# A change to a kernel

A Trainium2 kernel in raw Bass. Each change is traced through the code before it is run; then its result is given, and at the end why.

## The inputs

From the reference program:

~~~python
D_MODEL = 2048
BATCH = 1
SEQ = 256
DEPTH = 1
DN_HEADS = 16
DN_DK = 128
DN_DV = 128
DN_CONV = 4
DN_CHUNK = 64
DN_QK = DN_HEADS * DN_DK
DN_V = DN_HEADS * DN_DV
DA_HEADS = 16
DA_HEAD_DIM = 64
DA_V_DIM = 2 * DA_HEAD_DIM
DA_QK = DA_HEADS * 2 * DA_HEAD_DIM
DA_V = DA_HEADS * DA_V_DIM
Q_BLOCK = 128
D_FF = -(-8 * D_MODEL // (3 * 256)) * 256
DEEPNORM_ALPHA = (2 * DEPTH) ** 0.25
DEEPNORM_BETA = (8 * DEPTH) ** -0.25
LN_EPS = 1e-5
RMS_EPS = 1e-6
IN_SIZES = (DN_QK, DN_QK, DN_V, DN_V, DN_HEADS, DN_HEADS, DA_QK, DA_QK, DA_V, D_MODEL, D_MODEL)
D_IN = sum(IN_SIZES)
kernel_name = 'hybrid_gdn_diffattn_alibi_deepnorm'
_drawn_inputs = setup_inputs
def setup_inputs(seed: int = 0) -> dict:
    key = jax.random.key(seed)
    ks = jax.random.split(key, 16)
    f32 = jnp.float32
    bounds = _partition_bounds()
    def dense(k, shape, fan_in, gain=1.0):
        return jax.random.normal(k, shape, f32) * (gain * fan_in ** -0.5)
    col_scale = np.ones((D_IN,), np.float32)
    col_scale[bounds[2]:bounds[3]] = DEEPNORM_BETA
    col_scale[bounds[8]:bounds[9]] = DEEPNORM_BETA
    x = jax.random.normal(ks[0], (BATCH, SEQ, D_MODEL), f32)
    w_in = dense(ks[1], (DEPTH, D_MODEL, D_IN), D_MODEL) * jnp.asarray(col_scale)
    conv_w = dense(ks[2], (DEPTH, DN_CONV, 2 * DN_QK + DN_V), DN_CONV)
    a_log = jnp.log(jax.random.uniform(ks[3], (DEPTH, DN_HEADS), f32, 1.0, 16.0))
    dt = jnp.exp(jax.random.uniform(ks[4], (DEPTH, DN_HEADS), f32, math.log(1e-3), math.log(1e-1)))
    dt_bias = dt + jnp.log(-jnp.expm1(-dt))
    dn_norm_w = 1.0 + 0.02 * jax.random.normal(ks[5], (DEPTH, DN_DV), f32)
    da_lambda = 0.1 * jax.random.normal(ks[6], (DEPTH, 4, DA_HEAD_DIM), f32)
    da_norm_w = 1.0 + 0.02 * jax.random.normal(ks[7], (DEPTH, DA_V_DIM), f32)
    w_branch_a = dense(ks[8], (DEPTH, DN_V, D_MODEL), DN_V, DEEPNORM_BETA)
    w_branch_b = dense(ks[9], (DEPTH, DA_V, D_MODEL), DA_V, DEEPNORM_BETA)
    w_out = dense(ks[10], (DEPTH, D_MODEL, D_MODEL), D_MODEL, DEEPNORM_BETA)
    ln_g = 1.0 + 0.02 * jax.random.normal(ks[11], (DEPTH, 2, D_MODEL), f32)
    ln_b = 0.02 * jax.random.normal(ks[12], (DEPTH, 2, D_MODEL), f32)
    w_gate = dense(ks[13], (DEPTH, D_MODEL, D_FF), D_MODEL, DEEPNORM_BETA)
    w_up = dense(ks[14], (DEPTH, D_MODEL, D_FF), D_MODEL, DEEPNORM_BETA)
    w_down = dense(ks[15], (DEPTH, D_FF, D_MODEL), D_FF, DEEPNORM_BETA)
    return {'x': x, 'w_in': w_in, 'conv_w': conv_w, 'a_log': a_log, 'dt_bias': dt_bias,
            'dn_norm_w': dn_norm_w, 'da_lambda': da_lambda, 'da_norm_w': da_norm_w,
            'w_branch_a': w_branch_a, 'w_branch_b': w_branch_b, 'w_out': w_out,
            'ln_g': ln_g, 'ln_b': ln_b, 'w_gate': w_gate, 'w_up': w_up, 'w_down': w_down}
def setup_inputs(seed=0):
    import zlib
    import numpy as np
    out = dict(_drawn_inputs(seed))
    spreads = {}
    factors = {'a_log': 3.048, 'dn_norm_w': 8.0, 'da_lambda': 3.354, 'da_norm_w': 8.0}
    for name, (base, spread) in spreads.items():
        noise = np.random.default_rng([zlib.crc32(name.encode()), seed]).standard_normal(out[name].shape)
        drawn = base * np.exp(spread * noise) if base else spread * noise
        out[name] = __import__('jax').numpy.asarray(drawn.astype(out[name].dtype))
    for name, factor in factors.items():
        out[name] = (out[name] * factor).astype(out[name].dtype)
    return out
~~~

## The kernel

This version passes the check below. Parts that the changes do not touch are left out, as marked.

~~~python
import math
from contextlib import ExitStack
import numpy as np
import concourse.bass as bass
from concourse import mybir
F32 = mybir.dt.float32
I32 = mybir.dt.int32
F32R = mybir.dt.float32r
ALU = mybir.AluOpType
ACT = mybir.ActivationFunctionType
X = mybir.AxisListType.X
P = 128
D = 2048
SEQ = 256
TOK = SEQ // P
KC = D // P
HEADS = 16
HB = 4
NB = HEADS // HB
CH = 64
# ... lines 21 to 23 left out
NG = 512
# ... lines 25 to 34 left out
ROUNDS = 5
# ... lines 36 to 50 left out
N_TILES = N_FFN + 2 * TPG * FG + 4 * (D_FF // P // TK)
LEVELS = 6
CONST = {}
_at = 0
for _n, _w in [("ident", P), ("after", P), ("same", P), ("upto", CH), ("eye", CH), ("incl", CH),
               ("pairs", CH), ("level", LEVELS * CH), ("negdist", 3 * P), ("slopes", HEADS)]:
    CONST[_n] = (_at, _at + _w)
    _at += _w
NCONST = _at
PARAM = {}
_at = 0
for _n, _w in [("conv", NB * 3 * HB * CONV), ("dnw", P), ("daw", P), ("dt", HEADS), ("alog", HEADS)]:
# ... lines 63 to 70 stand in the diff
    ctx = ExitStack()
    def sb(name, shape, dt=F32):
        return ctx.enter_context(nc.sbuf_tensor(name, shape, dt))
    def sem(name):
        return ctx.enter_context(nc.semaphore(name))
    with ctx:
        act_x = sb("act_x", [P, 2, KC, SEQ], F32R)
        act_a = sb("act_a", [P, 2, KC, SEQ], F32R)
        dn = ExitStack()
        def tmp(name, shape):
            return dn.enter_context(nc.sbuf_tensor(name, shape, F32))
        cT = tmp("cT", [P, 3, HB, SEQ])
        decm = tmp("decm", [P, 8, P])
        AT = tmp("AT", [P, 8, P])
        QKT = tmp("QKT", [P, 8, P])
        TTf = tmp("TTf", [P, 8, P])
        T = tmp("T", [P, 8, CH])
        Pm = tmp("Pm", [P, 8, CH])
        Tc = tmp("Tc", [P, 8, SB])
        TTc = tmp("TTc", [P, 8, SB])
        Pc = tmp("Pc", [P, 8, SB])
        masks = tmp("masks", [P, 7, SB])
        vr = tmp("vr", [P, 2, HB, P])
        ktail = tmp("ktail", [P, HB, P])
        vn = tmp("vn", [P, 2, HB, P])
# ... lines 96 to 101 stand in the diff
        y = gates[:, 0]
        lnp = gates[:, 1]
        raw = sb("raw", [P, RING, TK, NG])
        whi = sb("whi", [P, RING, TK, NG], F32R)
        wlo = sb("wlo", [P, RING, TK, NG], F32R)
        cst = sb("cst", [P, NCONST])
        par = sb("par", [P, NPARAM])
        scal = sb("scal", [P, NB, NSC])
        cur = sb("cur", [P, NSC])
        cw = sb("cw", [P, 3, HB, CONV])
        sm = sb("sm", [P, 72])
        dsm = sb("dsm", [P, NDS])
        half = sb("half", [P, 8])
        lam = sb("lam", [P, 2])
        g_all = sb("g_all", [P, TOK * HEADS])
        pz = sb("pz", [P, 4, TOK * HEADS])
        lnst = sb("lnst", [P, TOK, 4, 6])
        lnmv = sb("lnmv", [P, TOK, 2])
        hraw = sb("hraw", [P, TOK, NG])
        qT = sb("qT", [P, HB, SEQ])
        kT = sb("kT", [P, HB, SEQ])
        vda = sb("vda", [P, TOK, NG])
        pr = sb("pr", [P, 2, 3 * P])
        pT = sb("pT", [P, 3 * P])
        oh = sb("oh", [P, TOK, P])
        pg = [[ctx.enter_context(nc.psum_tensor(f"pg{a}{t}", [P, NG], F32)) for t in range(TOK)] for a in range(2)]
        B = [ctx.enter_context(nc.psum_tensor(f"B{i}", [P, NG], F32)) for i in range(4)]
        def c(name):
            a, b = CONST[name]
            return cst[:, a:b]
        def s_(name):
            a, b = SC[name]
            return cur[:, a:b]
        ident = c("ident")
        B4 = [b[:, :].rearrange("p (h d) -> p h d", h=HB) for b in B]
        B8 = [b[:, :].rearrange("p (h d) -> p h d", h=8) for b in B]
        C8 = [b[:, 0:8 * SB].rearrange("p (h d) -> p h d", h=8) for b in B]
        def bc(ap, n):
            return ap.unsqueeze(2).broadcast_to([P, ap.shape[1], n])
        def rep(ap, m):
            return ap.unsqueeze(1).broadcast_to([P, m, ap.shape[1]])
# ... lines 143 to 148 stand in the diff
            return buf[:, :, :, :].rearrange("p t h d -> p (t h) d")
        xt4 = [cT[:, 0], cT[:, 1], cT[:, 2], flat(units(vn)).rearrange("p (h s) -> p h s", h=HB)]
        xres = [b[:, :, :].rearrange("p h s -> p (h s)").rearrange("p (t n) -> p t n", t=TOK) for b in (qT, kT)]
        w_first = flat(AT[:, :, :])[:, 0:NG].rearrange("p (k c) -> p k c", c=2 * HEADS)
        w_ab2 = act_a[:, 0, 0:4, :].rearrange("p a b -> p (a b)").rearrange("p (k c) -> p k c", c=4 * HEADS)
        warm = flat(TTf[:, :, :])
        def xt(a, b):
            return xt4[a // 4][:, a % 4:a % 4 + b - a, :]
        vr8, vn8, od8 = units(vr), units(vn), units(od)
        zs8 = zs[:, :, :].rearrange("p t n -> p (t n)").rearrange("p (i d) -> p i d", d=P)
        def ring(r):
            return whi[:, r], wlo[:, r]
        def stay(i):
            return [flat(act_b[:, f, 4 * i:4 * i + 4, :]).rearrange("p (k n) -> p k n", k=TK) for f in range(2)]
# ... lines 163 to 189 left out
        counted = """pe_conv dve_conv act_silu dve_cw act_tap
            dve_rows pe_dt act_decay pe_ktok act_sqk dve_ktail pe_kk dve_at dve_t act_tt pe_p dve_p pe_t
            pe_p21 act_p21 pe_x21 act_x21 pe_v dve_v pe_kq dve_qk
# ... lines 193 to 196 left out
        N = {n: sem(n) for n in once + counted}
# ... lines 198 to 228 left out
        block = ctx.enter_context(nc.Block())
        @block.sync
        def _(sp):
# ... lines 232 to 244 left out
            sp.dma_start(w_first, w_ab.rearrange("p (k c) -> p k c", c=2 * HEADS)).then_inc(ab_full, 16)
            sp.dma_start(cst[:, :], consts).then_inc(const_full, 16)
            sp.dma_start(par[:, :], params).then_inc(const_full, 16)
            sp.dma_start(vda[:, 0, 0:4 * CH], lam_in).then_inc(const_full, 16)
# ... lines 249 to 261 left out
            sp.wait_ge(N["dve_oT2"], 1 + HEADS)
            for g in range(2):
                sp.dma_start(xres[g], xrow[g]).then_inc(xres_full[g], 16)
            for i in range(6):
# ... lines 266 to 268 left out
                if 1 <= i < 5:
                    a = slice((i - 1) * NG, i * NG)
# ... lines 271 to 287 left out
        def _(pe):
            def mm(o, l, r, start=True, stop=True):
                return nc.tensor.matmul(o, l, r, start=start, stop=stop)
            def gemm_tile(n, q, a, k0, pair, last):
# ... lines 292 to 298 left out
                for k in range(TK):
# ... lines 300 to 302 left out
                    for t in range(TOK):
# ... lines 304 to 306 left out
                        mm(pg[pair][t][:, :], xh, whi[:, r, k, :], first, False)
                        mm(pg[pair][t][:, :], xh, wlo[:, r, k, :], False, False)
                        end = mm(pg[pair][t][:, :], xl, whi[:, r, k, :], False, last and k == TK - 1)
                end.then_inc(tile_used, 1)
            def half_tile(m, at, x, k0, pair, t, first, last):
                pe.wait_ge(hi_done, m + 1)
                pe.wait_ge(lo_done, m + 1)
                for k in range(TK):
                    xh = x[:, 0, k0 + k, t * P:(t + 1) * P]
                    xl = x[:, 1, k0 + k, t * P:(t + 1) * P]
                    mm(pg[pair][t][:, :], xh, at[0][:, k, :], first and k == 0, False)
                    mm(pg[pair][t][:, :], xh, at[1][:, k, :], False, False)
                    end = mm(pg[pair][t][:, :], xl, at[0][:, k, :], False, last and k == TK - 1)
                return end
            def prologue(s):
                if s in (2, 3):
# ... lines 323 to 325 left out
                    for k in range(8 * (s - 2), 8 * (s - 1)):
# ... lines 327 to 329 left out
                        for f in range(2):
                            last = mm(B[0][0:4 * HEADS, 0:SEQ], w_ab2[:, k, :], act_x[:, f, k, :],
# ... lines 332 to 334 left out
                if s == 4:
# ... lines 336 to 338 left out
                    for t in range(TOK):
                        last = mm(B[1][:, 32 * t:32 * t + 32], oh[0:4 * HEADS, t, :], pz[0:4 * HEADS, 3, :])
                    last.then_inc(N["pe_abT"], 1)
                if s == 8:
                    pe.wait_ge(N["dve_pro"], 1)
                    mm(B[2][:, 0:32], c("same"), g_all[:, :])
                    mm(B[2][:, 32:64], c("after"), g_all[:, :]).then_inc(N["pe_sc0"], 1)
# ... lines 346 to 352 left out
            def turn_conv(j, kind, half):
# ... lines 354 to 361 left out
                for i in range(2):
                    for t in range(TOK):
                        h = 2 * half + i
                        last = nc.tensor.transpose(B[0][:, i * SEQ + t * P:i * SEQ + (t + 1) * P],
                                                   hraw[:, t, h * P:(h + 1) * P], ident)
                last.then_inc(N["pe_conv"], 1)
            def dn_conv(j, s):
                for kind, slots in enumerate(CONV_SLOTS):
                    if s in slots:
                        turn_conv(j, kind, slots.index(s))
            def waits_end():
                pe.sem_inc(N["pe_passed"], 1)
            def sub(q):
                return slice(q * SB, (q + 1) * SB)
            def dn_build(j, s):
                if s == 11:
# ... lines 378 to 384 stand in the diff
                    pe.wait_ge(N["act_decay"], 1 + j + 1)
                    for t in range(TOK):
                        for h in range(HB):
                            last = nc.tensor.transpose(B4[3 - 2 * t][:, h, :], cT[:, 0, h, t * P:(t + 1) * P], ident)
                    last.then_inc(N["pe_ktok"], 1)
                if s == 14:
                    pe.wait_ge(N["act_sqk"], 1 + j + 1)
                    pe.wait_ge(N["dve_ktail"], 1 + j + 1)
                    for t in range(TOK):
                        for h in range(HB):
                            kc = cT[:, 0, h, t * P:(t + 1) * P]
                            last = mm(B4[2 + t][:, h, :], kc, kc)
                    last.then_inc(N["pe_kk"], 1)
                if 17 <= s < 17 + 2 * ROUNDS:
                    r, odd = divmod(s - 17, 2)
                    if not odd:
                        pe.wait_ge(N["dve_t"], 1 + (ROUNDS + 1) * j + r + 1)
                        waits_end()
                        for i in range(8):
                            if r < ROUNDS - 1:
                                for q in range(4):
                                    a = sub(q)
                                    last = mm(C8[1][a, i, :], AT[a, i, a], Tc[a, i, :])
                            else:
                                for q in (0, 2):
                                    last = mm(C8[1][sub(q + 1), i, :], AT[sub(q), i, sub(q + 1)], Tc[sub(q), i, :])
                        last.then_inc(N["pe_p"], 1)
                    else:
                        pe.wait_ge(N["dve_p"], 1 + ROUNDS * j + r + 1)
                        waits_end()
                        for i in range(8):
                            if r < ROUNDS - 1:
                                for q in range(4):
                                    a = sub(q)
                                    last = mm(C8[2][a, i, :], Pc[a, i, :], TTc[a, i, :])
                            else:
                                for q in (0, 2):
                                    b = sub(q + 1)
                                    last = mm(C8[2][sub(q), i, :], Pc[b, i, :], TTc[b, i, :])
                        last.then_inc(N["pe_t"], 1)
                if s == 27:
# ... lines 426 to 439 stand in the diff
                    if t == 0:
                        pe.wait_ge(N["act_silu"], 1 + 3 * j + 2)
                    else:
                        pe.wait_ge(N["dve_v"], 1 + 2 * j + 1)
                    for h in range(HB):
                        last = nc.tensor.transpose(B4[0][:, h, :], cT[:, 1, h, t * P:(t + 1) * P], ident)
                    last.then_inc(N["pe_v"], 1)
                if s in (28, 29):
                    t = s - 28
                    if t == 0:
                        pe.wait_ge(N["act_silu"], 1 + 3 * j + 3)
                    for h in range(HB):
                        last = mm(B4[3 * t][:, h, :], cT[:, 0, h, t * P:(t + 1) * P], cT[:, 2, h, t * P:(t + 1) * P])
                    last.then_inc(N["pe_kq"], 1)
            def dn_scan(j, s, alone=False):
                if s == 0:
                    pe.wait_ge(N["act_x21"], 1 + j + 1)
                    pe.wait_ge(N["dve_v"], 1 + 2 * j + 2)
                    for h in range(HB):
                        last = mm(B4[1][:, h, :], TTf[:, h, :], vr[:, 0, h, :])
                    last.then_inc(N["pe_z"], 1)
                if s == 1:
                    pe.wait_ge(N["dve_vn"], 1 + 2 * j + 1)
                    pe.wait_ge(N["dve_qk"], 1 + 2 * j + 2)
                    for h in range(HB):
                        last = mm(B4[2][:, h, :], ktail[:, h, :], vn[:, 0, h, :])
                    last.then_inc(N["pe_so"], 1)
                    for h in range(HB):
                        last = mm(B4[3][:, h, :], QKT[:, h, :], vn[:, 0, h, :])
                    last.then_inc(N["pe_so"], 1)
                if s == 2:
                    pe.wait_ge(N["act_s"], 1 + j + 1)
                    for h in range(HB):
                        mm(B4[1][:, h, :], cT[:, 0, h, P:SEQ], S[:, h, :])
                        last = mm(B4[0][:, h, :], cT[:, 2, h, P:SEQ], S[:, h, :])
                    last.then_inc(N["pe_ks"], 1)
                if s == 3:
                    pe.wait_ge(N["dve_r"], 1 + j + 1)
                    for h in range(HB):
                        last = mm(B4[2][:, h, :], TTf[:, HB + h, :], vr[:, 1, h, :])
                    last.then_inc(N["pe_z"], 1)
                if s == 4:
                    pe.wait_ge(N["dve_vn"], 1 + 2 * j + 2)
                    pe.wait_ge(N["act_o0"], 1 + j + 1)
                    for h in range(HB):
                        last = mm(B4[3][:, h, :], QKT[:, HB + h, :], vn[:, 1, h, :])
# ... lines 486 to 500 left out
            def da_turn(j, which, half, e, first):
# ... lines 502 to 505 left out
                for i in range(2):
                    for t in range(TOK):
                        h = 2 * half + i
                        last = nc.tensor.transpose(B[0][:, i * SEQ + t * P:i * SEQ + (t + 1) * P],
                                                   hraw[:, t, h * P:(h + 1) * P], ident)
                last.then_inc(N["pe_qkT"], 1)
            def da_mix(j, s, turning):
                for h, s0 in enumerate(HEAD_SLOTS):
                    if s == s0:
# ... lines 515 to 517 left out
                        for t in range(TOK):
                            for m in range(2):
                                a = slice(m * CH, (m + 1) * CH)
                                last = mm(B[1 + m][:, t * P:t * P + (t + 1) * P],
                                          qT[a, h, t * P:(t + 1) * P], kT[a, h, 0:(t + 1) * P])
                        last.then_inc(N["pe_s"], 1)
                    if s == s0 + 4:
# ... lines 525 to 527 left out
                        for i in range(3):
                            last = nc.tensor.transpose(B[3][:, i * P:(i + 1) * P], pr[:, 0, i * P:(i + 1) * P], ident)
                        last.then_inc(N["pe_pT"], 1)
                    if s == s0 + 5:
                        pe.wait_ge(N["act_pT"], 1 + HB * j + h + 1)
                        mm(B[3][:, 0:P], pT[:, 0:P], vda[:, 0, h * P:(h + 1) * P])
                        mm(B[3][:, P:2 * P], pT[:, P:2 * P], vda[:, 0, h * P:(h + 1) * P], True, False)
                        mm(B[3][:, P:2 * P], pT[:, 2 * P:3 * P], vda[:, 1, h * P:(h + 1) * P], False, True
                           ).then_inc(N["pe_pv"], 1)
                    if s == s0 + 7:
# ... lines 538 to 542 left out
                        for t in range(TOK):
                            last = nc.tensor.transpose(B[0][:, t * P:(t + 1) * P], oh[:, t, :], ident)
# ... lines 545 to 564 left out
            for i in range(WARM):
                mm(B[3][:, :], warm[:, 0:P], warm[:, 0:NG])
# ... lines 567 to 593 left out
            def pair_of_groups(n, g, regs, after, x1=False):
                if x1:
                    first_up(n, g)
                for i in range(1 if x1 else 0, 2):
                    pe.wait_ge(evac[i], g)
                    for q in range(TPG):
                        gemm_tile(n + i * TPG + q, q, regs[i], TK * q, i, q == TPG - 1)
                        if i == 0 and q == 1 and after:
                            after()
            pe.wait_ge(N["dve_oT2"], 1 + HEADS)
            g0 = 4 * NB + 2
            pair_of_groups(N_BR, g0, (act_a, act_b), None)
            with pe.Fori(1, NB) as j:
                pair_of_groups(N_BR + 2 * TPG * j, g0 + j, (act_a, act_b), lambda: turn_rows(j - 1))
# ... lines 608 to 619 left out
            for i in range(4):
                pe.wait_ge(evac[i % 2], g0 + NB + i // 2)
# ... lines 622 to 663 left out
        def _(act):
            def copy(o, i, scale=1.0):
                return nc.scalar.activation(o, i, ACT.Copy, scale=scale)
            def split(n, s):
# ... lines 668 to 672 left out
                copy(whi[:, r], raw[:, r]).then_inc(hi_done, 1)
            def split_to(m, used, at):
                act.wait_ge(raw_full[m % RING], 16 * (m // RING + 1))
                act.wait_ge(tile_used, used)
                copy(at[0], raw[:, m % RING]).then_inc(hi_done, 1)
            def x_in(i):
                a, b = XP[i]
                act.wait_ge(xt_full[i], 16)
                copy(act_x[:, 0, a:b, :], xt(a, b)).then_inc(x_hi, 1)
            def w_in(i):
                if i < HALVED:
                    act.wait_ge(half_full[i], 16)
                    copy(whi[:, i, 0], raw[:, i, 0]).then_inc(first_hi, 1)
                    act.wait_ge(raw_full[i], 16)
                    copy(whi[:, i, 1], raw[:, i, 1]).then_inc(hi_done, 1)
                else:
                    act.wait_ge(raw_full[i], 16)
                    copy(whi[:, i], raw[:, i]).then_inc(hi_done, 1)
# ... lines 691 to 696 left out
            copy(w_ab2[:, :, 0:2 * HEADS], w_first).then_inc(N["act_ab2"], 1)
            def prologue(s):
                if s == 4:
                    act.wait_ge(N["pe_ab"], 1)
                    copy(oh[0:4 * HEADS, :, :], B[0][0:4 * HEADS, 0:SEQ].rearrange("p (t d) -> p t d", t=TOK)
                         ).then_inc(N["act_abT"], 1)
                if s == 5:
                    act.wait_ge(const_full, 48)
                    act.wait_ge(N["pe_abT"], 1)
                    for t in range(TOK):
                        nc.scalar.activation(scal[:, :, 4 * t:4 * t + 4],
                                             B[1][:, 32 * t:32 * t + HEADS].rearrange("p (j h) -> p j h", h=HB),
                                             ACT.Sigmoid).then_inc(N["act_lam"], 1)
                    act.wait_ge(N["dve_lam"], 1)
                    nc.scalar.activation(lam[:, :], lam[:, :], ACT.Exp).then_inc(N["act_lam"], 1)
                    act.wait_ge(N["dve_sc0"], 1)
                    nc.scalar.activation(pz[:, 1, :], pz[:, 1, :], ACT.Exp, scale=-1.0)
                    nc.scalar.activation(pz[:, 3, 0:HEADS], par[:, slice(*PARAM["alog"])], ACT.Exp
                                         ).then_inc(N["act_pro"], 1)
# ... lines 716 to 721 stand in the diff
                            last = nc.scalar.activation(scal[:, :, a0:a0 + 4],
                                                        B[2][:, at + HEADS * t:at + HEADS * t + HEADS]
                                                        .rearrange("p (j h) -> p j h", h=HB), ACT.Exp)
                    last.then_inc(N["act_tot"], 1)
            def rows_out(pair, dst, func=ACT.Copy):
                for t in range(TOK):
                    last = nc.scalar.activation(dst(t), pg[pair][t][:, :], func)
                last.then_inc(evac[pair], 1)
            def dn_evac(n, i, j):
                act.wait_ge(tile_used, n)
                if i < 3:
                    act.wait_ge(N["pe_conv"], 1 + 6 * j + 2 * i)
# ... lines 734 to 737 left out
            def dn_conv(j, s):
                for kind, slots in enumerate(CONV_SLOTS):
                    if s in slots:
# ... lines 741 to 745 left out
                        for i in range(2):
                            h = 2 * half + i
                            last = nc.scalar.activation(cT[:, kind, h, :], B[0][:, i * SEQ:(i + 1) * SEQ], ACT.Copy,
# ... lines 749 to 753 left out
            def dn_build(j, s):
# ... lines 755 to 760 left out
                if s == 13:
                    act.wait_ge(N["pe_ktok"], 1 + j + 1)
                    act.wait_ge(N["dve_oh"], 1 + 2 * j)
                    for t in range(TOK):
                        last = nc.scalar.activation(QKT[:, 4 * t:4 * t + 4, :], B4[3 - 2 * t], ACT.Square)
                    last.then_inc(N["act_sqk"], 1)
                if s == 25:
                    act.wait_ge(N["dve_t"], 1 + (ROUNDS + 1) * j + ROUNDS)
                    for q in range(4):
                        a = slice(q * SB, (q + 1) * SB)
                        copy(TTf[a, :, a], TTc[a])
                    for q in range(2):
                        a = slice(q * SB, (q + 1) * SB)
# ... lines 774 to 784 stand in the diff
                    copy(S[:, :, :], B4[2]).then_inc(N["act_s"], 1)
                    act.wait_ge(N["pe_so"], 1 + 2 * j + 2)
                    copy(od[:, 0], B4[3]).then_inc(N["act_o0"], 1)
                if s == 5:
                    act.wait_ge(N["dve_o1"], 1 + j + 1)
                    nc.scalar.activation(QKT[:, :, :], od8, ACT.Square).then_inc(N["act_osq"], 1)
                    act.wait_ge(N["pe_qtok"], 1 + j + 1)
                    for t in range(TOK):
                        last = nc.scalar.activation(AT[:, 4 * t:4 * t + 4, :], B4[t], ACT.Square)
                    last.then_inc(N["act_sqq"], 1)
                if s - 1 in OT_SLOTS:
                    t = OT_SLOTS.index(s - 1)
                    act.wait_ge(N["pe_oT"], 1 + 2 * j + t + 1)
                    copy(hi(act_a, HB * j, HB, t * P, (t + 1) * P), B4[2 + t if alone else 0]).then_inc(N["act_oT"], 1)
# ... lines 799 to 825 left out
            def da_turns(j, s, first):
                for which, slots in enumerate(DA_TURN_FIRST if first else DA_TURN):
                    if s in slots:
# ... lines 829 to 831 left out
                        copy((qT, kT)[which][:, 2 * half:2 * half + 2, :],
                             B[0][:, :].rearrange("p (h s) -> p h s", h=2), CH ** -0.5 if which == 0 else 1.0
                             ).then_inc(N["act_qkT"], 1)
            def da_mix(j, s):
# ... lines 836 to 844 left out
                for h, s0 in enumerate(HEAD_SLOTS):
                    if s == s0 + 4:
                        act.wait_ge(N["pe_pT"], 1 + HB * j + h + 1)
                        act.wait_ge(N["pe_pv"], 1 + HB * j + h)
                        copy(pT[:, :], B[3][:, 0:3 * P]).then_inc(N["act_pT"], 1)
                    if s == s0 + 5:
                        act.wait_ge(N["pe_pv"], 1 + HB * j + h + 1)
                        for t in range(TOK):
                            last = nc.scalar.activation(pr[:, 1, t * P:(t + 1) * P], B[3][:, t * P:(t + 1) * P],
                                                        ACT.Square, accum_out=sm[:, 40 + t:41 + t])
                        last.then_inc(N["act_oss"], 1)
                    if s == s0 + 7:
                        act.wait_ge(N["pe_oT2"], 1 + HB * j + h + 1)
                        copy(hi(act_b, HB * j + h, 1), B[0][:, 0:SEQ].unsqueeze(1)).then_inc(N["act_oT2"], 1)
# ... lines 859 to 875 left out
            def turn_rows(cnt, place):
                buf, k = place
                act.wait_ge(N["pe_mT"], 1 + cnt + 1)
                for t in range(TOK):
                    copy(hi(buf, k, 4, t * P, (t + 1) * P), B4[t]).then_inc(N["act_mT"], 1)
            def pair_of_groups(n, after):
                for s in range(2 * TPG):
                    split(n, s)
                    if s == 1 and after:
                        after()
# ... lines 886 to 893 left out
            def split_x1(t, cq):
                i = 4 * t + cq
                act.wait_ge(N["pe_x1T"], i + 1)
                copy(act_a[:, 0, 4 * cq:4 * cq + 4, t * P:(t + 1) * P], B4[i % 4]).then_inc(N["act_x1T"], 1)
# ... lines 898 to 970 left out
        def _(dve):
            V = nc.vector
            def tt(o, a, b, op):
                return V.tensor_tensor(o, a, b, op)
            def ts(o, a, s1, op0, s2=None, op1=None):
                if op1 is None:
                    return V.tensor_scalar(o, a, s1, None, op0)
                return V.tensor_scalar(o, a, s1, s2, op0, op1)
            def stt(o, a, s, b, op0, op1):
                return V.scalar_tensor_tensor(out=o, in0=a, scalar=s, in1=b, op0=op0, op1=op1)
# ... lines 981 to 989 left out
            def split(n, s):
# ... lines 991 to 995 left out
                tt(wlo[:, r], raw[:, r], whi[:, r], ALU.subtract).then_inc(lo_done, 1)
            def split_to(m, used, at):
                dve.wait_ge(hi_done, m + 1)
                dve.wait_ge(tile_used, used)
                tt(at[1], raw[:, m % RING], at[0], ALU.subtract).then_inc(lo_done, 1)
            pro = Chain(dve, N["pro_chain"])
            V.memset(warm, 0.0).then_inc(zeros, 1)
            V.memset(T[:, :, :], 0.0)
            def x_in(i):
                a, b = XP[i]
                dve.wait_ge(x_hi, i + 1)
                tt(act_x[:, 1, a:b, :], xt(a, b), act_x[:, 0, a:b, :], ALU.subtract).then_inc(x_lo, 1)
            def w_in(i):
                if i < HALVED:
                    dve.wait_ge(first_hi, i + 1)
                    tt(wlo[:, i, 0], raw[:, i, 0], whi[:, i, 0], ALU.subtract).then_inc(first_lo, 1)
                    dve.wait_ge(hi_done, i + 1)
                    tt(wlo[:, i, 1], raw[:, i, 1], whi[:, i, 1], ALU.subtract).then_inc(lo_done, 1)
                else:
                    dve.wait_ge(hi_done, i + 1)
                    tt(wlo[:, i], raw[:, i], whi[:, i], ALU.subtract).then_inc(lo_done, 1)
# ... lines 1017 to 1022 left out
            tt(w_ab2[:, :, 2 * HEADS:4 * HEADS], w_first, w_ab2[:, :, 0:2 * HEADS], ALU.subtract
               ).then_inc(N["dve_ab2"], 1)
            def prologue(s):
                if s == 4:
                    dve.wait_ge(const_full, 48)
                    m0, e0 = CONST["pairs"][0], CONST["eye"][0]
                    for q in range(4):
                        a, f = slice(q * SB, (q + 1) * SB), q % 2 * SB
                        V.tensor_copy(masks[a, 0:6, :], cst[a, m0:m0 + 6 * CH].rearrange("p (m c) -> p m c", c=CH)
                                      [:, :, f:f + SB])
                        V.tensor_copy(masks[a, 6, :], cst[a, e0 + f:e0 + f + SB])
                    tt(pz[0:4 * HEADS, 3, :], ident[0:4 * HEADS, 0:2 * HEADS], ident[0:4 * HEADS, 2 * HEADS:4 * HEADS],
                       ALU.add).then_inc(N["dve_two"], 1)
                    a0 = CONST["negdist"][0]
# ... lines 1037 to 1042 stand in the diff
                                    ).then_inc(N["dve_lam"], 1)
                if s == 5:
                    dve.wait_ge(N["act_lam"], 2)
                    for t in range(TOK):
                        pro(tt(pz[:, 0, t * HEADS:(t + 1) * HEADS], B[1][:, 32 * t + HEADS:32 * t + 2 * HEADS], par[:, slice(*PARAM["dt"])],
                               ALU.add))
                    stt(pz[:, 1, :], pz[:, 0, :], -1.0, pz[:, 0, :], ALU.mult, ALU.max).then_inc(N["dve_sc0"], 1)
                if s == 6:
                    dve.wait_ge(N["act_pro"], 1)
                    e, r, r2 = pz[:, 1, :], pz[:, 2, :], g_all[:, :]
                    pro(ts(r, e, 2.0, ALU.add))
                    pro(V.reciprocal(r, r))
                    pro(tt(r, r, e, ALU.mult))
                    pro(tt(r2, r, r, ALU.mult))
                    pro(ts(e, r2, 2.0 / 17, ALU.mult, 2.0 / 15, ALU.add))
                    for k in range(6, -1, -1):
                        pro(tt(e, e, r2, ALU.mult))
                        pro(ts(e, e, 2.0 / (2 * k + 1), ALU.add))
                    pro(tt(e, e, r, ALU.mult))
                    pro(stt(e, pz[:, 0, :], 0.0, e, ALU.max, ALU.add))
# ... lines 1063 to 1074 stand in the diff
                    a0 = PARAM["conv"][0]
                    V.tensor_copy(cw[:, :, :, :].rearrange("p k h c -> p (k h c)").unsqueeze(1),
                                  par[:, a0:a0 + NB * 48].rearrange("p (j c) -> p j c", j=NB)
                                  [:, bass.ds(j, 1), :]).then_inc(N["dve_cw"], 1)
                for kind, slots in enumerate(CONV_SLOTS):
                    if s not in slots:
                        continue
                    half = slots.index(s)
                    link = Chain(dve, N["conv_chain"], 1 + CONV_LINKS * j + 2 * (2 * kind + half))
                    dve.wait_ge(N["act_tap"], 1 + 6 * j + 2 * kind + half + 1)
                    for back in range(1, CONV):
                        for i in range(2):
                            h = 2 * half + i
                            w = cw[:, kind, h, CONV - 1 - back:CONV - back]
                            dst = cT[:, kind, h, back:SEQ]
                            ins = stt(dst, B[0][:, i * SEQ:(i + 1) * SEQ - back], w, dst, ALU.mult, ALU.add)
                        if back == CONV - 1:
                            ins.then_inc(N["dve_conv"], 1)
                        else:
                            link(ins)
            def dn_build(j, s, ch):
# ... lines 1096 to 1102 stand in the diff
                    ch(V.tensor_reduce(d_("ss"), QKT[:, :, :], X, ALU.add))
                    ch(ts(d_("ss"), d_("ss"), RMS_EPS, ALU.add))
                    ch(V.reciprocal(d_("e"), d_("ss")))
                    ch(tt(d_("e"), d_("e"), s_("beta"), ALU.mult))
                    seed(d_("rk"), d_("ss")).then_inc(N["dve_ss"], 1)
                if s == 14:
                    dve.wait_ge(N["act_decay"], 1 + j + 1)
                    ch(tt(AT[:, :, :], decm[:, :, :], bc(d_("e"), P), ALU.mult))
                if s == 15:
                    dve.wait_ge(N["pe_kk"], 1 + j + 1)
# ... lines 1113 to 1119 stand in the diff
                        last = tt(TTc[a], AT[a, :, a], rep(masks[:, 0, :], 8)[a], ALU.mult)
                    ch(last)
                    ch(tt(TTc[:, :, :], rep(masks[:, 6, :], 8), TTc[:, :, :], ALU.subtract))
                    V.transpose(flat(Tc[:, :, :]), flat(TTc[:, :, :])).then_inc(N["dve_t"], 1)
                if 17 <= s < 17 + 2 * ROUNDS:
                    r, odd = divmod(s - 17, 2)
                    if not odd:
                        dve.wait_ge(N["pe_p"], 1 + ROUNDS * j + r + 1)
                        if r < ROUNDS - 1:
                            tt(Pc[:, :, :], C8[1], rep(masks[:, r + 2, :], 8), ALU.mult).then_inc(N["dve_p"], 1)
                        else:
                            V.tensor_copy(Pc[:, :, :], C8[1]).then_inc(N["dve_p"], 1)
                    else:
                        dve.wait_ge(N["pe_t"], 1 + ROUNDS * j + r + 1)
                        if r < ROUNDS - 1:
                            ch(tt(TTc[:, :, :], TTc[:, :, :], C8[2], ALU.subtract))
                            V.transpose(flat(Tc[:, :, :]), flat(TTc[:, :, :])).then_inc(N["dve_t"], 1)
                        else:
                            for q in (0, 2):
                                a, b = (slice((q + o) * SB, (q + o + 1) * SB) for o in range(2))
                                ins = ts(TTf[a, :, b], C8[2][a], -1.0, ALU.mult)
                            ch(ins)
                            V.transpose(T[SB:CH, :, 0:SB], TTf[0:SB, :, SB:CH]).then_inc(N["dve_t"], 1)
                if s == 25:
                    ch(tt(decm[:, :, :], decm[:, :, :], rep(c("same"), 8), ALU.mult))
                if s in (20, 22):
# ... lines 1146 to 1149 left out
                    tt(vr[:, t], B4[0], bc(d_("rinv")[:, HB * t:HB * (t + 1)], P), ALU.mult).then_inc(N["dve_v"], 1)
# ... lines 1151 to 1155 left out
            def dn_scan(j, s, ch, alone=False):
                if s in (0, 3):
                    t = s // 3
                    dve.wait_ge(N["pe_z"], 1 + 2 * j + t + 1)
                    tt(vn[:, t], B4[1 + t], bc(d_("e")[:, HB * t:HB * (t + 1)], P), ALU.mult).then_inc(N["dve_vn"], 1)
                if s == 2:
                    dve.wait_ge(N["pe_ks"], 1 + j + 1)
                    eg = bc(s_("eg")[:, HB:2 * HB], P)
                    ch(tt(vn[:, 1], B4[1], eg, ALU.mult))
                    tt(vr[:, 1], vr[:, 1], vn[:, 1], ALU.subtract)
                    tt(od[:, 1], B4[0], eg, ALU.mult).then_inc(N["dve_r"], 1)
                    dve.wait_ge(N["dve_r"], 1 + j + 1)
                if s == 3:
                    dve.wait_ge(evac[1], 2 * j + 2)
                    ch(tt(zs8, zs8, rep(par[:, slice(*PARAM["dnw"])], 8), ALU.mult))
# ... lines 1171 to 1173 left out
                if s == 6:
                    dve.wait_ge(N["act_osq"], 1 + j + 1)
                    ch(tt(od8, od8, zs8, ALU.mult))
                    ch(V.tensor_reduce(d_("os"), QKT[:, :, :], X, ALU.add))
                    dve.wait_ge(N["act_sqq"], 1 + j + 1)
                    ch(V.tensor_reduce(d_("qs"), AT[:, :, :], X, ALU.add))
# ... lines 1180 to 1182 left out
                if s == 10:
                    dve.wait_ge(N["pool_rs"], 1 + j + 1)
                    for t in range(TOK):
                        tt(od[:, t], od[:, t], bc(d_("rs")[:, HB * t:HB * (t + 1)], P), ALU.mult
                           ).then_inc(N["dve_oh"], 1)
                if s - 1 in OT_SLOTS:
                    t = OT_SLOTS.index(s - 1)
                    dve.wait_ge(N["act_oT"], 1 + 2 * j + t + 1)
                    tt(lo(act_a, HB * j, HB, t * P, (t + 1) * P), B4[2 + t if alone else 0],
                       hi(act_a, HB * j, HB, t * P, (t + 1) * P), ALU.subtract).then_inc(N["dve_oT"], 1)
# ... lines 1193 to 1209 left out
            def da_mix(j, s, ch):
                if s == 0:
                    a0 = CONST["slopes"][0]
                    ch(V.tensor_copy(sm[:, 44:48].unsqueeze(1), cst[:, a0:a0 + HEADS].rearrange(
                        "p (j h) -> p j h", j=NB)[:, bass.ds(j, 1), :]))
                for h, s0 in enumerate(HEAD_SLOTS):
                    if s == s0:
                        dve.wait_ge(N["pe_s"], 1 + HB * j + h + 1)
                        dve.wait_ge(N["act_oss"], 1 + HB * j + h)
                        for m in range(2):
                            ins = stt(pr[:, m, :], c("negdist"), sm[:, 44 + h:45 + h], B[1 + m][:, 0:3 * P],
# ... lines 1221 to 1223 left out
                        V.tensor_reduce(sm[:, 24:26], pr[:, :, 0:P], X, ALU.max)
                        ch(V.tensor_reduce(sm[:, 26:28], pr[:, :, P:3 * P], X, ALU.max))
                        ts(sm[:, 28:32], sm[:, 24:28], -1.0, ALU.mult).then_inc(N["dve_mx"], 1)
                    if s == s0 + 2:
                        dve.wait_ge(N["act_exp"], 1 + HB * j + h + 1)
                        ch(V.reciprocal(sm[:, 36:40], sm[:, 32:36]))
# ... lines 1230 to 1233 left out
                        for r, (a, b) in enumerate([(0, P), (P, 3 * P)]):
                            ins = stt(pr[:, 0, a:b], pr[:, 0, a:b], sm[:, 36 + 2 * r:37 + 2 * r], pr[:, 1, a:b],
                                      ALU.mult, ALU.subtract)
                        ins.then_inc(N["dve_pd"], 1)
                    if s == s0 + 5:
# ... lines 1239 to 1242 left out
                        ch(tt(oh[:, :, :], B[3][:, 0:SEQ].rearrange("p (t d) -> p t d", t=TOK), bc(sm[:, 48:50], P),
                              ALU.mult))
                        stt(oh[:, :, :], oh[:, :, :], 1.0 - LAMBDA_INIT, rep(par[:, slice(*PARAM["daw"])], TOK),
                            ALU.mult, ALU.mult).then_inc(N["dve_oh2"], 1)
                    if s == s0 + 7:
                        dve.wait_ge(N["act_oT2"], 1 + HB * j + h + 1)
                        tt(lo(act_b, HB * j + h, 1), B[0][:, 0:SEQ].unsqueeze(1), hi(act_b, HB * j + h, 1), ALU.subtract
# ... lines 1250 to 1255 left out
            def turn_rows(cnt, place):
                buf, k = place
                for t in range(TOK):
                    dve.wait_ge(N["act_mT"], 1 + 2 * cnt + t + 1)
                    ins = tt(lo(buf, k, 4, t * P, (t + 1) * P), B4[t], hi(buf, k, 4, t * P, (t + 1) * P), ALU.subtract)
# ... lines 1261 to 1284 left out
            for g in range(3):
# ... lines 1286 to 1303 left out
                for t in range(TOK):
                    ins = V.bn_stats(lnst[:, t, g, :], y[:, t, g * NG:(g + 1) * NG])
                ins.then_inc(xres_used, 1)
            lnc = Chain(dve, N["ln_chain"])
            def moments(t):
                lnc(V.bn_aggr(lnmv[:, t, :], lnst[:, t, :, :].rearrange("p g s -> p (g s)")))
# ... lines 1310 to 1313 left out
            def gain(i, t, cq):
                a = slice(cq * NG, (cq + 1) * NG)
# ... lines 1316 to 1318 left out
            def split_x1(t, cq):
                i = 4 * t + cq
                dve.wait_ge(N["act_x1T"], i + 1)
                tt(act_a[:, 1, 4 * cq:4 * cq + 4, t * P:(t + 1) * P], B4[i % 4],
                   act_a[:, 0, 4 * cq:4 * cq + 4, t * P:(t + 1) * P], ALU.subtract).then_inc(N["dve_x1T"], 1)
            def split_ffn(f):
                split_to(N_FFN + f, N_FFN + f - TPG + 1, ffn_at(f))
            def last_group(t):
# ... lines 1327 to 1333 left out
                lnc(V.bn_stats(lnst[:, t, 3, :], yv))
# ... lines 1335 to 1391 left out
            def down_last(n, g, tiles, cnt, place):
                for i in range(4):
# ... lines 1394 to 1404 left out
                    for t in range(TOK):
# ... lines 1406 to 1416 left out
                        if i == 3:
                            lnc(V.bn_stats(lnst[:, t, i, :], yv))
# ... lines 1419 to 1422 left out
                    if i < 3:
                        for t in range(TOK):
                            ins = V.bn_stats(lnst[:, t, i, :], y[:, t, i * NG:(i + 1) * NG])
# ... lines 1426 to 1433 left out
def _constants():
    i = np.arange(P)
    same = (i[:, None] // CH == i[None, :] // CH)
    cc = np.arange(CH)
    ic = i % CH
    out = np.zeros((P, NCONST), np.float32)
    def put(name, a):
        out[:, slice(*CONST[name])] = a
    put("ident", np.eye(P))
    put("after", same & (i[:, None] > i[None, :]))
    put("same", same)
# ... lines 1445 to 1457 left out
    put("slopes", np.broadcast_to(np.exp2(-8.0 * np.arange(1, HEADS + 1) / HEADS), (P, HEADS)))
    early = np.concatenate([same & (i[:, None] <= i[None, :]), np.broadcast_to(i[:, None] < CH, (P, P)),
                            np.broadcast_to(i[:, None] >= CH, (P, P))], 1).astype(np.float32)
# ... lines 1461 to 1464 left out
def kernel(**inputs):
# ... lines 1466 to 1470 left out
    qkv = HEADS * P
    at = {"q": 0, "k": qkv, "v": 2 * qkv, "z": 3 * qkv}
    ab = w[:, 4 * qkv:4 * qkv + 2 * HEADS]
    o = 4 * qkv + 2 * HEADS
# ... lines 1475 to 1507 left out
    data = {
        "xT": x.T.reshape(4, 4, P, SEQ).transpose(0, 2, 1, 3),
        "xrow": x.reshape(TOK, P, 4, NG).transpose(2, 1, 0, 3),
        "weights": weights,
        "w_ab": ab.reshape(KC, P, 2 * HEADS).transpose(1, 0, 2).reshape(P, -1),
# ... lines 1513 to 1523 left out
~~~

## The check

Each version is built for the chip and then run in the instruction-level simulator with its race detector on. The run must end, and the outputs must be finite and agree with the reference within bounds. A version can fail by a data race, a semaphore race, a deadlock, NaN or inf, wrong values, a read of memory that it has not written, or a refusal by the build. The simulator fills memory that was never written with NaN and refuses most reads of bytes that still belong to an earlier tile. The race detector takes semaphore waits and drains, with what follows from them, as order. Queue order serves between TensorE's matmuls and transposes, except in the row-tile case below; on another engine it does not order a compute instruction's write after an earlier compute instruction's read, whatever the distance. It also counts as data races, when nothing orders them, two engines on one PSUM bank and 32-partition quadrant, reads included; two matmuls from different row tiles of one tiling mode into one bank and quadrant; and two Pool instructions in which different Q7 cores both read or both write the same 16 partitions, the cores being counted from each operand's start partition. A wait on an engine's compute instruction covers its earlier compute instructions. Most reads of SBUF or PSUM bytes last written under another tensor's name are refused, padding included.

## Change 1, to the kernel above

~~~diff
--- before.py
+++ after.py
@@ -63,8 +63,8 @@
     PARAM[_n] = (_at, _at + _w)
     _at += _w
 NPARAM = _at
-SC = {"beta": (0, 8), "g": (8, 16), "eg": (16, 24), "tail": (24, 32)}
-NSC = 32
+SC = {"beta": (0, 8), "g": (8, 16), "eg": (16, 24), "tail": (24, 32), "glo": (32, 40)}
+NSC = 40
 DS = {"e": (0, 8), "rinv": (8, 16), "rk": (16, 24), "ss": (24, 32), "qs": (32, 40), "os": (40, 48), "rs": (48, 56)}
 NDS = 56
 def build(nc, xT, xrow, weights, w_ab, consts, early, params, lam_in, ln_in, out):
@@ -96,6 +96,9 @@
         od = tmp("od", [P, 2, HB, P])
         S = tmp("S", [P, HB, P])
         zs = tmp("zs", [P, 2, NG])
+        g_hi, g_lo = (dn.enter_context(nc.sbuf_tensor(n, [P, 8, P], F32R)) for n in ("g_hi", "g_lo"))
+        after_r = dn.enter_context(nc.sbuf_tensor("after_r", [P, P], F32R))
+        g_r = dn.enter_context(nc.sbuf_tensor("g_r", [P, TOK * HEADS], F32R))
         dn.close()
         act_b = sb("act_b", [P, 2, KC, SEQ], F32R)
         gates = sb("gates", [P, 2, TOK, D])
@@ -143,6 +146,8 @@
         def d_(name):
             a, b = DS[name]
             return dsm[:, a:b]
+        def by_body(ap):
+            return ap.rearrange("p (j h) -> p j h", h=HB)
         def flat(ap):
             return ap.rearrange("p a b -> p (a b)")
         def units(buf):
@@ -378,7 +383,8 @@
                     pe.wait_ge(N["dve_rows"], 1 + j + 1)
                     pe.wait_ge(N["act_sqq"], 1 + j)
                     for t in range(TOK):
-                        last = mm(B[1 + t][:, :], c("after"), flat(AT[:, 4 * t:4 * t + 4, :]))
+                        mm(B[1 + t][:, :], after_r[:, :], flat(g_hi[:, 4 * t:4 * t + 4, :]), True, False)
+                        last = mm(B[1 + t][:, :], after_r[:, :], flat(g_lo[:, 4 * t:4 * t + 4, :]), False, True)
                     last.then_inc(N["pe_dt"], 1)
                 if s == 13:
                     pe.wait_ge(N["act_silu"], 1 + 3 * j + 1)
@@ -426,14 +432,16 @@
                     pe.wait_ge(N["dve_t"], 1 + (ROUNDS + 1) * (j + 1))
                     pe.wait_ge(N["act_tt"], 1 + j + 1)
                     waits_end()
-                    for i in range(8):
-                        last = mm(B8[1][CH:P, i, :], AT[0:CH, i, CH:P], T[0:CH, i, :])
+                    for i in range(HB):
+                        mm(B8[1][CH:P, i, :], AT[0:CH, i, CH:P], T[0:CH, i, :])
+                        last = mm(B8[1][0:CH, HB + i, :], AT[0:CH, HB + i, CH:P], T[0:CH, HB + i, :])
                     last.then_inc(N["pe_p21"], 1)
                 if s == 28:
                     pe.wait_ge(N["act_p21"], 1 + j + 1)
                     waits_end()
-                    for i in range(8):
-                        last = mm(B8[2][0:CH, i, :], Pm[CH:P, i, :], TTf[CH:P, i, CH:P])
+                    for i in range(HB):
+                        mm(B8[2][0:CH, i, :], Pm[CH:P, i, :], TTf[CH:P, i, CH:P])
+                        last = mm(B8[1][0:CH, i, :], Pm[0:CH, HB + i, :], Pm[0:CH, i, :])
                     last.then_inc(N["pe_x21"], 1)
                 if s in (20, 22):
                     t = (s - 20) // 2
@@ -716,6 +724,7 @@
                     act.wait_ge(x_lo, len(XP))
                 if s == 8:
                     act.wait_ge(N["pe_sc0"], 1)
+                    copy(g_r[:, :], g_all[:, :])
                     for t in range(TOK):
                         for f, at in (("eg", 0), ("tail", 32)):
                             a0 = SC[f][0] + 4 * t
@@ -774,11 +783,16 @@
                         last = copy(T[a, :, a], Tc[a])
                     last.then_inc(N["act_tt"], 1)
                 if s == 27:
+                    act.wait_ge(N["dve_t"], 1 + (ROUNDS + 1) * (j + 1))
+                    act.wait_ge(N["act_tt"], 1 + j + 1)
+                    copy(Pm[0:CH, 0:HB, :], TTf[CH:P, HB:8, CH:P])
                     act.wait_ge(N["pe_p21"], 1 + j + 1)
-                    copy(Pm[CH:P], B8[1][CH:P]).then_inc(N["act_p21"], 1)
+                    copy(Pm[CH:P, 0:HB, :], B8[1][CH:P, 0:HB, :])
+                    copy(Pm[0:CH, HB:8, :], B8[1][0:CH, HB:8, :]).then_inc(N["act_p21"], 1)
                 if s == 28:
                     act.wait_ge(N["pe_x21"], 1 + j + 1)
-                    copy(TTf[0:CH, :, CH:P], B8[2][0:CH], -1.0).then_inc(N["act_x21"], 1)
+                    copy(TTf[0:CH, 0:HB, CH:P], B8[2][0:CH, 0:HB, :], -1.0)
+                    copy(TTf[0:CH, HB:8, CH:P], B8[1][0:CH, 0:HB, :], -1.0).then_inc(N["act_x21"], 1)
             def dn_scan(j, s, alone=False):
                 if s == 1:
                     act.wait_ge(N["pe_so"], 1 + 2 * j + 1)
@@ -1037,6 +1051,7 @@
                     pro(ts(c("same"), cst[:, a0:a0 + P], -1e9, ALU.is_ge))
                     pro(tt(c("after"), c("same"), ident, ALU.subtract))
                     pro(ts(c("same"), c("after"), -1.0, ALU.mult, 1.0, ALU.add))
+                    V.tensor_copy(after_r[:, :], c("after"))
                     lv = vda[:, 0, 0:4 * CH].rearrange("p (a b d) -> p a b d", a=2, b=2)
                     pro(tt(vda[:, 1, 0:2 * CH].rearrange("p (a d) -> p a d", a=2), lv[:, :, 0, :], lv[:, :, 1, :], ALU.mult))
                     V.tensor_reduce(lam[:, :], vda[:, 1, 0:2 * CH].rearrange("p (a d) -> p a d", a=2), X, ALU.add
@@ -1063,12 +1078,15 @@
                     for t in range(TOK):
                         a = slice(t * HEADS, (t + 1) * HEADS)
                         pro(stt(g_all[:, a], e[:, a], -1.0, pz[:, 3, 0:HEADS], ALU.mult, ALU.mult))
-                        g0 = SC["g"][0] + 4 * t
-                        pro(V.tensor_copy(scal[:, :, g0:g0 + 4], g_all[:, a].rearrange("p (j h) -> p j h", h=HB)))
                     dve.wait_ge(N["act_lam"], 3)
                     ts(lam[:, 0:1], lam[:, 0:1], lam[:, 1:2], ALU.subtract, LAMBDA_INIT, ALU.add).then_inc(N["dve_pro"], 1)
                 if s == 9:
                     dve.wait_ge(N["act_tot"], 1)
+                    for t in range(TOK):
+                        g0, l0 = (SC[n][0] + 4 * t for n in ("g", "glo"))
+                        a = slice(t * HEADS, (t + 1) * HEADS)
+                        pro(V.tensor_copy(scal[:, :, g0:g0 + 4], by_body(g_r[:, a])))
+                        pro(tt(scal[:, :, l0:l0 + 4], by_body(g_all[:, a]), by_body(g_r[:, a]), ALU.subtract))
             def dn_conv(j, s):
                 if s == 4:
                     dve.wait_ge(N["act_tap"], 1 + 6 * j)
@@ -1096,7 +1114,8 @@
                 if s == 9:
                     ch(V.tensor_copy(cur[:, :].unsqueeze(1), scal[:, bass.ds(j, 1), :]))
                     dve.wait_ge(N["pe_p21"], 1 + j)
-                    tt(AT[:, :, :], rep(c("same"), 8), bc(s_("g"), P), ALU.mult).then_inc(N["dve_rows"], 1)
+                    tt(g_hi[:, :, :], rep(c("same"), 8), bc(s_("g"), P), ALU.mult)
+                    tt(g_lo[:, :, :], rep(c("same"), 8), bc(s_("glo"), P), ALU.mult).then_inc(N["dve_rows"], 1)
                 if s == 13:
                     dve.wait_ge(N["act_sqk"], 1 + j + 1)
                     tt(ktail[:, :, :], B4[3], bc(s_("tail")[:, 0:HB], P), ALU.mult).then_inc(N["dve_ktail"], 1)
@@ -1113,7 +1132,6 @@
                     for t in range(TOK):
                         last = tt(AT[:, 4 * t:4 * t + 4, :], B4[2 + t], AT[:, 4 * t:4 * t + 4, :], ALU.mult)
                     last.then_inc(N["dve_at"], 1)
-                if s == 16:
                     dve.wait_ge(N["dve_at"], 1 + j + 1)
                     for q in range(4):
                         a = slice(q * SB, (q + 1) * SB)
~~~

### Trace

1. The hunks, in order.
 - `SC` gains `"glo": (32, 40)` and `NSC` becomes 40, so `scal` and `cur` grow.
 - Four F32R tensors, `g_hi`, `g_lo`, `after_r` and `g_r`, enter the `dn` stack before `dn.close()`.
 - `by_body` is a view helper.
 - PE s == 11: banks B[1] and B[2] now get two F32R matmuls per token tile, signalled by `pe_dt`.
 - PE s == 27/28: units 4 to 7 move to partitions 0:64 of B[1]. Step 28 writes B[2] and B[1].
 - ACT prologue s == 8 writes `g_r`. ACT s == 27/28 does new copies through `Pm[0:CH]`.
 - DVE prologue s == 4 writes `after_r`. The `g` columns move to s == 9, with `glo` added.
 - DVE body s == 9 writes `g_hi` and `g_lo` instead of `AT`. The s == 16 block joins s == 15.

2. `SC`/`NSC`: `scal` is 4*40*4 = 640 bytes (was 512) and `cur` 160 (was 128). The `cur` copy takes a whole `scal[:, bass.ds(j, 1), :]` row. Columns 32:40 are written by `tt(scal[:, :, l0:l0 + 4], ...)` for t = 0 and 1, at 32:36 and 36:40. This closes.

3. Space of the `dn` stack, in bytes per partition. The printed declarations from `cT` to `zs` are contiguous:
 - cT 12288
 - decm, AT, QKT, TTf 4*4096 = 16384, running total 28672
 - T and Pm 2*2048, total 32768
 - Tc, TTc, Pc with SB = 32 (four sub-blocks of 128 partitions): 3*1024, total 35840
 - masks 7*32*4 = 896, total 36736
 - vr 4096, ktail 2048, vn 4096, total 46976
 - od 4096, S 2048, zs 4096, total 57216

 The additions are g_hi 4096 and g_lo 4096 (65408), after_r 512 (65920) and g_r 128 (66048).

4. What lands there after `dn.close()`? `act_b` is 2*16*256*4 = 32768 and `gates` is 2*2*2048*4 = 32768, together 65536. Before the change the temporaries ended at 57216, inside that range. Now they end at 66048, 512 bytes beyond it. The next allocation is `raw = sb("raw", [P, RING, TK, NG])`, which with stack placement begins at offset 65536. So `after_r` (65408 to 65920) has its last 384 bytes under `raw`, and `g_r` (65920 to 66048) lies wholly under `raw`. All sizes are multiples of 128 bytes, so padding does not move the boundary. The shared bytes are the first 512 of `raw` slot 0, columns 0:128 of its k = 0 half.

5. Is `raw` idle while `after_r` and `g_r` live? It is not. `raw` is the weight ring: `split_to` and `w_in` read `raw[:, m % RING]` and wait on `raw_full[m % RING]` at `16 * (m // RING + 1)`. Slot 0 is therefore refilled by DMA every RING tiles. `after_r` is written once in the prologue and read by PE at s == 11 in every body with `dn_build`.

6. Could an ordering separate `V.tensor_copy(after_r[:, :], c("after"))` from every DMA into slot 0? The exact SP waits are left out. A ring refill of tile m + RING needs tile m to be consumed, whose last DVE act is `lo_done`. If DVE has already split slot 0's tile m, its `lo_done` increment preceded the `after_r` copy, so the refill may be in flight during the copy. If DVE has not yet split it, that tile's DMA was released by an older `lo_done`, and DVE has not yet waited for its arrival. Either way one DMA write into slot 0 is unordered with the DVE write. The ACT read `raw[:, r]` in `split` is similarly exposed. `g_r` repeats this: ACT writes it at s == 8 and DVE reads it at s == 9.

7. Later effects: PE would load `after_r` whose last 96 columns hold weight bytes, and a read of bytes last written under another name is refused. That read, or a read of slot 0 after the `after_r` write, comes after the two unordered writes have met.

8. Does the whole allocation still fit? RING is left out. `TK` is 2, from `stay`: 1024 elements are viewed as k by n with n = 512. The tensors outside the ring sum to about 163136 bytes with the new 160. Each RING slot adds 3*4096 = 12288, so RING = 4 would give about 212288, against about 208 KiB usable on the Trainium skill's SBUF page. A build refusal is not forced, but the margin is thin if RING is 4.

9. PE s == 11: `g_hi` is F32R and `after_r` F32R, so both operands match. The first matmul has start True and the second False, on the same 512 columns. `g_hi` is rewritten next body after DVE waits `pe_p21` at `1 + j`, which follows `pe_dt` on PE. This closes apart from step 6.

10. PE s == 27: all eight matmuls read rows 0:64, with outputs at partitions 64:128 and 0:64 of B[1]. They share one row tile, so no row-tile conflict arises. The last DVE reads of B[1] precede the waited `dve_t` value.

11. PE s == 28: the row-64 matmuls go to B[2], and the row-0 matmuls go to B[1] partitions 0:64. The banks differ. PE waits `act_p21`, carried by the last ACT copy, so both B[1] reads are finished. The result of unit 4 + i is `Pm[0:CH, 4+i]` transposed times `Pm[0:CH, i]`, and the latter holds `TTf[CH:P, 4+i, CH:P]`. The algebra equals the old one.

12. ACT s == 27 reads `TTf[CH:P, HB:8, CH:P]` after `dve_t` at 1 + 6(j+1) and `act_tt`. For j = 0 that is 7: base 1, one at the seed and five rounds. The off-diagonal zero block under `warm` was memset. The earlier PE read of `Pm` is covered by the previous `pe_x21` wait. ACT s == 28 reads both banks after `pe_x21`, and the scan's B[1] write waits `act_x21`. This closes.

13. DVE s == 15/16: `TTc` is built after `dve.wait_ge(N["dve_at"], 1 + j + 1)`, so the new `AT` is complete. Dropping the `g` copies from the earlier prologue step is safe, because s == 9 comes before any `cur` read of those columns. `g_r` is read after `act_tot`, whose last increment follows the ACT copy.

14. Weighing: the rearranged algebra and its waits hold. The deciding fault is the overlay total, 66048 against 65536, which puts `after_r` and `g_r` under live ring slot 0. The unordered DVE write against the slot's DMA is met in the prologue, before the body. A refused cross-name read is the close second, and wrong values would follow only if neither were caught. The forecast is a data race.

Verdict before the run: it fails with a data race (chance of passing: 6 in 100).

### Result

The version read memory that it had not written, or went out of bounds.

~~~text
RuntimeError: Attempt to read data for sbuf tensor raw (id: 31) accessed memory that's potentially conflicting with
  - after_r (line 100, 
~~~

## Trying a fix

Steps 4 and 7 found this: `raw` (id 31) starts at 65536, and `after_r`, declared at line 100, spans 65408 to 65920. The printed list is cut after `after_r`; `g_r` lay there too. Moving `after_r` out ends the `dn` stack at 65536.

~~~diff
--- before.py
+++ after.py
@@ -98,5 +98,4 @@
         zs = tmp("zs", [P, 2, NG])
         g_hi, g_lo = (dn.enter_context(nc.sbuf_tensor(n, [P, 8, P], F32R)) for n in ("g_hi", "g_lo"))
-        after_r = dn.enter_context(nc.sbuf_tensor("after_r", [P, P], F32R))
         g_r = dn.enter_context(nc.sbuf_tensor("g_r", [P, TOK * HEADS], F32R))
         dn.close()
@@ -128,4 +127,5 @@
         pT = sb("pT", [P, 3 * P])
         oh = sb("oh", [P, TOK, P])
+        after_r = sb("after_r", [P, P], F32R)
         pg = [[ctx.enter_context(nc.psum_tensor(f"pg{a}{t}", [P, NG], F32)) for t in range(TOK)] for a in range(2)]
         B = [ctx.enter_context(nc.psum_tensor(f"B{i}", [P, NG], F32)) for i in range(4)]
~~~

The stack becomes 65408 + 128 = 65536 bytes, exactly what `act_b` and `gates` cover, so nothing of it reaches `raw`. `after_r` gets 512 bytes of its own. If RING is 4, the total rises from 212288 to 212800, against about 208 KiB usable, so next to nothing remains. The risks are that thin margin and an early use of the upper half of `gates` in a left-out line, where `g_hi`, `g_lo` and `g_r` now lie. The remaining waits traced as sound, so passing is likely. Chance of passing: 78 in 100.

The patched version passed the check.

The run confirms that the refusal is gone and that the version builds and fits; it was not run on a chip. The patch cures the fault: it separates the bytes, adds no wait and keeps the whole change. It gives up 512 bytes of space per partition. The forecast's total rests on a guess at the left-out RING. No printed line calls for another mend. The hunks were tested only together, so none is proven alone.

## Why change 1 failed

Temporaries whose bytes are reused after `dn.close()` must not reach a buffer that is in use while they still hold needed data. Here that limit is the start of `raw`, behind `act_b` and `gates`. Before the change the temporaries ended 8320 bytes short of it.

A chip would be harmed too (not run): these are the same physical bytes. Either a weight tile is split with mask values in it, or a refill replaces the mask that PE reads in every body with `dn_build`.

The trace in hindsight. The overlap arithmetic in steps 3 to 5 was right; the ranking in steps 6, 7 and 14 was not. Step 7 says that the refused read "comes after the two unordered writes have met". That assumed the detector reports the write pair first, although step 6 had just noted that the SP waits are left out, so its "Either way" was not established.

The printed code shows a likely direct route to the refusal. Weight tiles are loaded into `raw` early, `after_r` is written in prologue s == 4, and `split` goes on reading `raw[:, r]`. A tile that has landed but is not yet split when the copy runs is then read with foreign bytes in it. No race report was printed; whether one would also have come was not tested.

The overlap of `g_r` that step 4 named is gone in the patched version, although its line did not move.

To carry over. When tensors are added to a stack closed early so that later buffers reuse its bytes, add up both sides and see which live buffer the excess reaches. If that buffer is a ring already loaded, weigh the refused cross-name read at least as highly as a race.
